# A change to a kernel

A Trainium2 kernel in Tile. Each change is traced through the code before it is run; then its result is given, and at the end why.

## The inputs

From the reference program:

~~~python
D_MODEL = 1024
BATCH = 1
SEQ = 256
DEPTH = 2
CTX_LEN = 256
GRID_W = 64
HEAD_DIM = 64
BRANCH_W = D_MODEL // 2
ATT_HEADS = BRANCH_W // HEAD_DIM
ATT_KV_HEADS = 2
ATT_GROUP = ATT_HEADS // ATT_KV_HEADS
WINDOW = 128
BLOCK = 128
ROPE_BASE = 10000.0
NEG_INF = -1e30
RWKV_HEADS = BRANCH_W // HEAD_DIM
RWKV_W = RWKV_HEADS * HEAD_DIM
W_LORA = 64
A_LORA = 64
G_LORA = 128
DECAY_SCALE = 0.606531
GN_EPS = 64e-5
S5_W = BRANCH_W
S5_GROUP_CH = 16
S5_GROUPS = S5_W // S5_GROUP_CH
S5_STATE = 64
D_FF = 2816
FFN_RES = 0.5
N_BRANCH = 3
N_MOD = 9
ALPHA = (2.0 * DEPTH) ** 0.25
BETA = (8.0 * DEPTH) ** -0.25
LN_EPS = 1e-6
ATT_Q = ATT_HEADS * HEAD_DIM
ATT_KV = ATT_KV_HEADS * HEAD_DIM
ATT_IN = ATT_Q + 2 * ATT_KV
RWKV_IN = 3 * RWKV_W + 2 * W_LORA + A_LORA + G_LORA
N_IN = ATT_IN + RWKV_IN + S5_W + N_BRANCH * D_MODEL
F32 = jnp.float32
kernel_name = 'hybrid_dit_gqa_rwkv7_s5_block'
~~~

## The kernel

This version passes the check below. Parts that the changes do not touch are left out, as marked.

~~~python
import math
from contextlib import ExitStack, nullcontext
import numpy as np
import concourse.bass as bass
import concourse.tile as tile
from concourse import mybir
from concourse._compat import with_exitstack
F32 = mybir.dt.float32
F32R = mybir.dt.float32r
AF = mybir.ActivationFunctionType
ALU = mybir.AluOpType
PSUM = bass.MemoryType.PSUM
DRAM = bass.MemoryType.DRAM
D = 1024
SEQ = 256
DEPTH = 2
DFF = 2816
NF = DFF // 128
ALPHA = (2.0 * DEPTH) ** 0.25
FFN_RES = 0.5
LN_EPS = 1e-6
P = 128
HIGH = 300
EARLY = ("AR", "BK", "bo", "v", "tm", "glo")
class Ctx:
    def __init__(self, ctx, tc):
        self.tc, self.nc = tc, tc.nc
        nc = self.nc
        self.cp = ctx.enter_context(tc.tile_pool(name="consts", bufs=1))
        self.up = ctx.enter_context(tc.tile_pool(name="u", bufs=16))
        self.tp = ctx.enter_context(tc.tile_pool(name="tiny", bufs=2))
        self.dp = ctx.enter_context(tc.tile_pool(name="dram", bufs=1, space=DRAM))
        self.uid = 0
        self.mm = None
    def pool(self, es, name, bufs=1):
        return es.enter_context(self.tc.tile_pool(name=name, bufs=bufs, reuse_waits="tile"))
    def weights(self, es, name, bufs, width=1024):
        self.wp, self.wb, self.wn = self.pool(es, f"w_{name}"), bufs, width
    def pools(self, es, name, slots, wbufs, nacc, width=1024):
        self.psum(es, name, nacc)
        self.sp = self.pool(es, f"s_{name}", slots)
        self.weights(es, name, wbufs, width)
    def psum(self, es, name, nacc, nwide=0):
        self.ps = es.enter_context(self.tc.tile_pool(name=f"ps_{name}", bufs=3, space=PSUM, reuse_waits="tile"))
        self.nacc, self.nwide, self.ntmp = nacc, nwide, 8 - nacc - 2 * nwide
    def wide(self):
        return self.ps.tile([P, 2, 512], F32, name=self.n("pw"), tag="pw", bufs=self.nwide)
    def q(self, tag, bufs):
        return self.qp.tile([P, 512], F32, name=self.n(tag), tag=tag, bufs=bufs)
    def s(self, tag, bufs, dtype=F32):
        pool = self.ep if tag in EARLY else self.sp
        return pool.tile([P, 512], dtype, name=self.n(tag), tag=tag, bufs=bufs)
    def late(self, base):
        return self.sp.tile([P, 512], F32, name=self.n(base), tag="late", bufs=12)
    def load_x(self, src, after=None):
        nc, xt = self.nc, []
        for i in range(4):
            xt.append([self.late("x") for _ in range(2)])
            if src[i] is not None:
                for h in range(2):
                    nc.sync.dma_start(xt[i][h], src[i][:, h * 512:h * 512 + 512])
        return xt
    def uslot(self, dtype=F32R, base="u"):
        return self.up.tile([P, 512], dtype, name=self.n(base), tag="u")
    def n(self, base):
        self.uid += 1
        return f"{base}_{self.uid}"
    def slot(self, dtype=F32, base="s"):
        return self.sp.tile([P, 512], dtype, name=self.n(base), tag="s")
    def big(self, n, base):
        return self.sp.tile([P, n], F32, name=self.n(base), tag=base, bufs=1)
    def acc(self):
        return self.ps.tile([P, 512], F32, name=self.n("acc"), tag="acc", bufs=self.nacc)
    def tmp(self):
        return self.ps.tile([P, 512], F32, name=self.n("pt"), tag="pt", bufs=self.ntmp)
    def split_w(self, src):
        nc = self.nc
        k, n = src.shape[1:]
        raw, hi, lo = (self.wp.tile([P, self.wn], dt, name=self.n(tag), tag=tag, bufs=b)
                       for tag, dt, b in zip(("wr", "wh", "wl"), (F32, F32R, F32R), self.wb))
        nc.sync.dma_start(raw.rearrange("p (k n) -> p k n", k=k), src)
        nc.scalar.copy(hi, raw)
        nc.vector.tensor_tensor(lo, raw, hi.bitcast(F32), ALU.subtract)
        return hi, lo
    def columns(self, w, c, n=P):
        v = w.rearrange("(k p) n -> p k n", p=P)
        out, step = [], self.wn // n
        for k0 in range(0, v.shape[1], step):
            hi, lo = self.split_w(v[:, k0:k0 + step, c:c + n])
            out += [(hi[:, i * n:i * n + n], lo[:, i * n:i * n + n]) for i in range(step)]
        return out
    def mm3(self, ps, wh, wl, xh, xl, first, last):
        nc = self.nc
        with self.tc.issue_after(self.mm) if first and self.mm is not None else nullcontext():
            nc.tensor.matmul(ps, wh, xh, start=first, stop=False)
        nc.tensor.matmul(ps, wh, xl, start=False, stop=False)
        i = nc.tensor.matmul(ps, wl, xh, start=False, stop=last)
        if last:
            self.mm = getattr(i, "ins", i)
    def rsqrt(self, out, var, eps):
        nc = self.nc
        shape = list(out.shape)
        t = self.tp.tile(shape, F32, name=self.n("rs"), tag="rs")
        e = self.tp.tile(shape, F32, name=self.n("re"), tag="re")
        nc.vector.tensor_scalar(t, var, eps, None, ALU.add)
        nc.gpsimd.memset(e, -0.5)
        nc.gpsimd.tensor_tensor(out, t, e, ALU.pow)
def ada(k, w_ada_l, b_ada_l, cond, groups, dst, rows_dram):
    nc = k.nc
    for chunks in groups:
        ps = k.tmp()
        n = len(chunks)
        m = 32 * n
        bt = k.wp.tile([P, 512], F32, name=k.n("mb"), tag="mb", bufs=1)
# ... lines 115 to 117 left out
        for kk in range(8):
            ws = []
            for ci in range(0, n, 2):
                w = k.wp.tile([P, 1024], F32, name=k.n("wa"), tag="wa", bufs=k.wb[3])
# ... lines 122 to 128 left out
        rows = k.wp.tile([P, 512], F32, name=k.n("mrow"), tag="mrow", bufs=1)
# ... lines 130 to 132 left out
        pt = k.tmp()
# ... lines 134 to 139 left out
def ln_stats(k, halves):
    nc = k.nc
    st = k.tp.tile([P, 2, 6], F32, name=k.n("bs"), tag="bs", bufs=4)
    for i, h in enumerate(halves):
        nc.vector.bn_stats(st[:, i, :], h)
    return ln_aggr(k, st)
def ln_aggr(k, st):
    nc = k.nc
    ag = k.tp.tile([P, 2], F32, name=k.n("ag"), tag="ag", bufs=4)
    nc.vector.bn_aggr(ag, st)
    r = k.tp.tile([P, 1], F32, name=k.n("rstd"), tag="rstd", bufs=4)
    k.rsqrt(r, ag[:, 1:2], LN_EPS)
    return ag, r
def modulate_T(k, xt, mods, shift, scale, streams=(0, 1)):
    nc = k.nc
    uh = [k.uslot() for _ in range(8)]
    ul = [k.uslot() for _ in range(8)]
    sc1 = k.tp.tile([P, 2, 8], F32, name=k.n("sc1"), tag="sc1")
    nc.vector.tensor_scalar(sc1, mods[:, :, scale * 8:scale * 8 + 8], 1.0, None, ALU.add)
    for s in streams:
        nrm = []
        for j in range(2):
            t = xt[2 * s + j]
            ag, r = ln_stats(k, t)
            nt = [k.slot(base="nrm") for _ in range(2)]
            for h in range(2):
                nc.vector.tensor_scalar(nt[h], t[h], ag[:, 0:1], r, ALU.subtract, ALU.mult)
            nrm.append(nt)
        for f in range(8):
            pt = k.tmp()
            for j in range(2):
                nc.tensor.transpose(pt[:, j * P:(j + 1) * P], nrm[j][f // 4][:, (f % 4) * P:(f % 4 + 1) * P], k.ident)
            v = k.sp.tile([P, 256], F32, name=k.n("v"), tag="v", bufs=2)
            nc.vector.tensor_scalar(v, pt[:, :256], sc1[:, s, f:f + 1],
                                    mods[:, s, shift * 8 + f:shift * 8 + f + 1], ALU.mult, ALU.add)
            sl = slice(s * 256, s * 256 + 256)
            nc.scalar.copy(uh[f][:, sl], v)
            nc.gpsimd.tensor_tensor(ul[f][:, sl], v, uh[f].bitcast(F32)[:, sl], ALU.subtract)
    return uh, ul
def bcast_rows(k, src_row, base):
    out = []
    for h in range(2):
        t = k.late(base)
        k.nc.scalar.dma_start(t, src_row[h * 512:(h + 1) * 512].rearrange("(o n) -> o n", o=1).broadcast_to([P, 512]))
        out.append(t)
    return out
class Residual:
    def __init__(self, k, xt, gates, g_row, b_row, res):
        self.k, self.xt, self.gates = k, xt, gates
        self.res = res
        self.g = bcast_rows(k, g_row, "g_bc")
        self.b = bcast_rows(k, b_row, "b_bc")
        self.st = {}
    def half(self, i, h, ps):
        k, nc = self.k, self.k.nc
        t = k.slot(base="rt")
        nc.vector.scalar_tensor_tensor(t, ps, self.res, self.gates[i // 2][h], ALU.mult, ALU.mult)
        x = self.xt[i][h]
        nc.vector.scalar_tensor_tensor(x, x, ALPHA, t, ALU.mult, ALU.add)
        if i not in self.st:
            self.st[i] = k.tp.tile([P, 2, 6], F32, name=k.n("rbs"), tag="rbs", bufs=6)
        nc.vector.bn_stats(self.st[i][:, h, :], x)
    def finish(self, i):
        k, nc = self.k, self.k.nc
        ag, r = ln_aggr(k, self.st[i])
        for h in range(2):
            x = self.xt[i][h]
            nc.vector.tensor_scalar(x, x, ag[:, 0:1], r, ALU.subtract, ALU.mult)
            nc.vector.tensor_tensor(x, x, self.g[h], ALU.mult)
            nc.vector.tensor_tensor(x, x, self.b[h], ALU.add)
def ffn(k, side, before, mods, mrows, base, w1, w2, g_row, b_row, u, nstream=2):
    nc = k.nc
    ntok = 256 * nstream
    uh, ul = u
    hh, hl = [], []
    for f in range(NF):
        pss = []
        for part in range(2):
            ws = k.columns(w1, part * DFF + f * P)
            ps = k.acc()
            for kk in range(8):
                k.mm3(ps[:, :ntok], *ws[kk], uh[kk][:, :ntok], ul[kk][:, :ntok], kk == 0, kk == 7)
            pss.append(ps)
        sg = k.slot(base="sg")
        nc.scalar.activation(sg[:, :ntok], pss[0][:, :ntok], AF.Silu)
        nc.vector.tensor_tensor(sg[:, :ntok], sg[:, :ntok], pss[1][:, :ntok], ALU.mult)
        h_hi, h_lo = k.slot(F32R, "hh"), k.slot(F32R, "hl")
        nc.scalar.copy(h_hi[:, :ntok], sg[:, :ntok])
        nc.gpsimd.tensor_tensor(h_lo[:, :ntok], sg[:, :ntok], h_hi.bitcast(F32)[:, :ntok], ALU.subtract)
        hh.append(h_hi)
        hl.append(h_lo)
        side(f)
    xt = before()
    gates = [bcast_rows(k, mrows[s, (base + 2) * D:(base + 3) * D], "gate") for s in range(nstream)]
    r = Residual(k, xt, gates, g_row, b_row, FFN_RES)
    down(k, r, hh, hl, w2, nstream)
    return xt
def down(k, r, hh, hl, w, nstream):
    nc = k.nc
    wv = w.rearrange("(f p) n -> p f n", p=P)
    nf, nt = len(hh), 2 * nstream
    for half in range(2):
        accs = [k.acc() for _ in range(nt)]
        step = k.wn // 512
        for f0 in range(0, nf, step):
            wh, wl = k.split_w(wv[:, f0:f0 + step, half * 512:half * 512 + 512])
            for i in range(nt):
                tk = slice(i * P, (i + 1) * P)
                for j in range(step):
                    f = f0 + j
                    sl = slice(j * 512, j * 512 + 512)
                    first, last = f == 0, f == nf - 1
                    nc.tensor.matmul(accs[i], hh[f][:, tk], wh[:, sl], start=first, stop=False)
                    nc.tensor.matmul(accs[i], hh[f][:, tk], wl[:, sl], start=False, stop=False)
                    nc.tensor.matmul(accs[i], hl[f][:, tk], wh[:, sl], start=False, stop=last)
        for i in range(nt):
            r.half(i, half, accs[i])
            if half:
                r.finish(i)
ATT_IN = 768
DECAY = 0.606531
GN_EPS = 64e-5
C = 64
NCH = 8
PF = dict(mu=0, w0=15, a0=23, kk=27, ka=31, rk=35, gg=39, gb=43, d=47, gl=51)
NPF = 55
def load_pf(k, l, a):
    nc = k.nc
    rows = k.tp.tile([NPF, P], F32, name=k.n("pfr"), tag="pfr", bufs=1)
    v = lambda ap: ap.rearrange("(r p) -> r p", p=P)
    mu = a["rwkv_mu"][l]
    q = [(0, 13, v(mu[0:1664])), (13, 1, v(mu[1664:1792])), (14, 1, v(mu[1728:1856])),
         (15, 8, a["rwkv_w0"][l].rearrange("d (r p) -> (d r) p", p=P)),
         (23, 4, v(a["rwkv_a0"][l])), (27, 4, v(a["rwkv_k_k"][l])), (31, 4, v(a["rwkv_k_a"][l])),
         (35, 4, a["rwkv_r_k"][l].rearrange("(r h) p -> r (h p)", h=2)),
         (39, 4, v(a["rwkv_gn_g"][l])), (43, 4, v(a["rwkv_gn_b"][l])), (47, 4, v(a["s5_d"][l])), (51, 4, v(a["s5_glu_b"][l]))]
    for r, n, ap in q:
        nc.scalar.dma_start(rows[r:r + n, :], ap)
    pt = k.tmp()
    nc.tensor.transpose(pt[:, :NPF], rows, k.ident[:NPF, :NPF])
    pf = k.tp.tile([P, NPF + 19], F32, name=k.n("pf"), tag="pf", bufs=2)
    nc.vector.tensor_copy(pf[:, :NPF], pt[:, :NPF])
    nc.vector.tensor_scalar(pf[:, NPF:NPF + 15], pf[:, 0:15], 0.5, None, ALU.mult)
    nc.vector.tensor_scalar(pf[:, 0:15], pf[:, 0:15], -1.0, 1.0, ALU.mult, ALU.add)
    nc.vector.tensor_scalar(pf[:, NPF + 15:NPF + 19], pf[:, PF["ka"]:PF["ka"] + 4], -1.0, 1.0, ALU.mult, ALU.add)
    return pf
def gemm_T(k, u, w, c, tok=512):
    nc = k.nc
    uh, ul = u
    ws = k.columns(w, c)
    ps = k.acc()
    for kk in range(8):
        k.mm3(ps[:, :tok], *ws[kk], uh[kk][:, :tok], ul[kk][:, :tok], kk == 0, kk == 7)
        if kk % 2 and kk < 7:
            yield tok / 400
    return ps
def shift_mix(k, ps, pf, row, ns=2, tag=None):
    nc = k.nc
    zm = k.qp.tile([P, 2, 258], F32, name=k.n("zm"), tag="zm", bufs=1)
    nc.gpsimd.memset(zm[:, :, 0:1], 0.0)
    nc.gpsimd.memset(zm[:, :, 257:258], 0.0)
    p2 = ps.rearrange("p (s t) -> p s t", s=2)[:, :ns]
    nc.scalar.activation(zm[:, :ns, 1:257], p2, AF.Copy, scale=pf[:, NPF + row:NPF + row + 1])
    o = (k.s if tag[0] in ("v", "glo") else k.q)(*tag)
    o2 = o.rearrange("p (s t) -> p s t", s=2)[:, :ns]
    nc.vector.scalar_tensor_tensor(o2, p2, pf[:, row:row + 1], zm[:, :ns, 0:256], ALU.mult, ALU.add)
    nc.gpsimd.tensor_tensor(o2, o2, zm[:, :ns, 2:258], ALU.add)
    return o
class Rwkv:
    def __init__(self, k, l, a, u, w_in, pf, ctx_out):
        self.k, self.l, self.a, self.u, self.w, self.pf, self.ctx_out = k, l, a, u, w_in, pf, ctx_out
        self.ns = 1 + ctx_out
        self.tok = 256 * self.ns
        self.yd = k.dp.tile([512, 512], F32, name=k.n("rwy"), tag=f"rwy{l}")
    def common(self):
        k, nc, u, pf, tok = self.k, self.k.nc, self.u, self.pf, self.tok
        ps = yield from gemm_T(k, u, self.w, ATT_IN + 1536)
        self.wlo = shift_mix(k, ps, pf, 12, tag=("lo", 2))
        nc.scalar.activation(self.wlo, self.wlo, AF.Tanh)
        ps = yield from gemm_T(k, u, self.w, ATT_IN + 1664)
        self.alo = shift_mix(k, ps, pf, 13, tag=("lo", 2))
        ps = yield from gemm_T(k, u, self.w, ATT_IN + 1728, tok)
        self.glo = shift_mix(k, ps, pf, 14, self.ns, tag=("glo", 1))
        nc.scalar.activation(self.glo[:, :tok], self.glo[:, :tok], AF.Sigmoid)
    def col(self, name, i):
        c = PF[name] + i
        return self.pf[:, c:c + 1]
    def prep(self, p, res):
        k, nc, pf, tok, ns = self.k, self.k.nc, self.pf, self.tok, self.ns
        cs = slice(p * P, (p + 1) * P)
        lw = k.qp.tile([P, 2, P], F32, name=k.n("lw"), tag="lw", bufs=2)
# ... lines 331 to 341 left out
        kk = k.q("kk", 2)
        nc.vector.tensor_scalar(kk, kx, self.col("kk", p), None, ALU.mult)
# ... lines 344 to 347 left out
        nc.scalar.activation(sq, ss, AF.Sqrt, bias=k.eps12)
# ... lines 349 to 353 left out
        nc.scalar.activation(av, pa, AF.Sigmoid, bias=self.col("a0", p))
# ... lines 355 to 365 left out
        AR, BK = [], []
        pc = k.tp.tile([P, 2, NCH], F32, name=k.n("pc"), tag="pc", bufs=2)
        ch = lambda ap: ap.rearrange("p (n c) -> p n c", c=C)
        for d in range(2):
# ... lines 370 to 385 left out
            for st in range(2):
# ... lines 387 to 392 left out
                A, B = k.s("AR", 8), k.s("BK", 4)
# ... lines 394 to 407 left out
        res.update(AR=AR, BK=BK, pc=pc, v=v, bonus=bonus, p=p)
    def front(self, pr):
        k, nc = self.k, self.k.nc
        AR, BK = pr["AR"], pr["BK"]
        G = [[k.sp.tile([P, 8, 128], F32, name=k.n("G"), tag="G", bufs=8) for _ in range(2)] for _ in range(2)]
# ... lines 413 to 426 left out
        sysd = k.dp.tile([2, 16, 64, 64], F32, name=k.n("sysd"), tag="sysd", bufs=2)
# ... lines 428 to 430 left out
        A = k.sp.tile([P, 16, 16], F32, name=k.n("sysA"), tag="sysA", bufs=1)
# ... lines 432 to 435 left out
        T = k.sp.tile([P, 2, 16, 16], F32, name=k.n("sysT"), tag="sysT", bufs=1)
        prd = k.sp.tile([P, 225], F32, name=k.n("sysP"), tag="sysP", bufs=1)
# ... lines 438 to 451 left out
        X0 = k.sp.tile([P, 2, 16, C], F32, name=k.n("X0"), tag="X0", bufs=1)
# ... lines 453 to 455 left out
        for _ in range(4):
            yield 2
    def back(self, pr):
        k, nc = self.k, self.k.nc
        BK, Gv, X0 = pr["BK"], pr["G"], pr["X0"]
        BT, Z = [], []
# ... lines 462 to 505 left out
        def mm(lhs, rhs):
            ps = k.tmp()
            for j in range(8):
                for h in range(2):
                    rows = slice(64 * h, 64 * h + 64)
                    nc.tensor.matmul(ps[rows, j * C:(j + 1) * C], lhs(j, h, rows), rhs[rows, j * C:(j + 1) * C],
                                     start=True, stop=True)
            return ps
        def double(st):
            LT = lambda j, h, rows: Gv(8 * st + j, 1 - h)[rows, 0:64]
# ... lines 516 to 538 left out
    def chain(self, pr):
        k, nc = self.k, self.k.nc
        AR, G = pr["AR"], pr["G"]
        o = pr["o"] = k.s("o", 1)
        S = None
        for st in range(2):
            out = st == 1 or self.ctx_out
            for n in range(4):
                Z = pr["Z"][2 * st + n // 2].rearrange("p (n d h c) -> p n d h c", n=2, d=2, h=2)[:, n % 2]
                BT = lambda d, h: pr["BT"][st][h][:, (2 * n + d) * C:(2 * n + d) * C + C]
# ... lines 549 to 559 left out
                Y = k.sp.tile([P, 128], F32, name=k.n("Y"), tag="Y", bufs=2)
# ... lines 561 to 578 left out
                if not last:
# ... lines 580 to 584 left out
                    Sn = k.sp.tile([P, 128], F32, name=k.n("S"), tag="S", bufs=2)
# ... lines 586 to 611 left out
                S = Sn
                yield 1.5
    def finish(self, pr):
        k, nc, p, n = self.k, self.k.nc, pr["p"], self.tok
        o = pr["o"]
        pm = k.tmp()
        nc.tensor.matmul(pm[:, :n], k.ones_bd, o[:, :n], start=True, stop=True)
        dv = k.s("tm", 2)
        nc.vector.scalar_tensor_tensor(dv[:, :n], pm[:, :n], -1.0 / 64, o[:, :n], ALU.mult, ALU.add)
        nc.scalar.activation(o[:, :n], dv[:, :n], AF.Square)
        pv = k.tmp()
        nc.tensor.matmul(pv[:, :n], k.ones_bd, o[:, :n], start=True, stop=True)
        nc.scalar.activation(o[:, :n], pv[:, :n], AF.Sqrt, bias=k.epsgn, scale=1.0 / 64)
        nc.vector.reciprocal(o[:, :n], o[:, :n])
        nc.vector.tensor_tensor(dv[:, :n], dv[:, :n], o[:, :n], ALU.mult)
        nc.vector.tensor_scalar(dv[:, :n], dv[:, :n], self.col("gg", p), self.col("gb", p), ALU.mult, ALU.add)
        nc.gpsimd.tensor_tensor(dv[:, :n], dv[:, :n], pr["bonus"][:, :n], ALU.add)
        lg = k.sp.tile([P, P], F32, name=k.n("lg"), tag="lg", bufs=1)
        nc.sync.dma_start(lg, self.a["rwkv_g2"][self.l][:, p * P:(p + 1) * P])
        pg = k.tmp()
        nc.tensor.matmul(pg[:, :n], lg, self.glo[:, :n], start=True, stop=True)
        nc.vector.tensor_tensor(dv[:, :n], dv[:, :n], pg[:, :n], ALU.mult)
        nc.sync.dma_start(self.yd[p * P:(p + 1) * P, :n], dv[:, :n])
    def first(self):
        pr = self.pr = [{} for _ in range(4)]
        yield from self.common()
        yield from self.prep(0, pr[0])
        yield from self.front(pr[0])
        for p in range(2):
            yield from both(self.back(pr[p]), self.prep(p + 1, pr[p + 1]))
            yield from both(self.chain(pr[p]), self.front(pr[p + 1]))
            self.finish(pr[p])
            yield
        yield from both(self.back(pr[2]), self.prep(3, pr[3]))
    def last(self):
        pr = self.pr
        yield from both(self.chain(pr[2]), self.front(pr[3]))
        self.finish(pr[2])
        yield from self.back(pr[3])
        yield from self.chain(pr[3])
        self.finish(pr[3])
        yield
def both(a, b):
    for c in a:
        next(b, None)
        yield c
    yield from b
def split_slot(k, v, n=512):
    nc = k.nc
    hi, lo = k.uslot(), k.uslot()
    nc.scalar.copy(hi[:, :n], v[:, :n])
    nc.gpsimd.tensor_tensor(lo[:, :n], v[:, :n], hi.bitcast(F32)[:, :n], ALU.subtract)
    return hi, lo
def rwkv_consts():
    s = np.arange(128)[:, None] % 64
    t = np.arange(64)[None, :]
    gm = np.concatenate([(s < t), (s <= t)], 1)
    m16 = (s // 32 == t // 32) & (s // 16 % 2 == 1) & (t // 16 % 2 == 0)
    m32 = (s >= 32) & (t < 32)
    ob = (np.arange(128)[:, None] // 64 == np.arange(128)[None, :] // 64)
    anti = s + t == 63
    sm = np.broadcast_to((np.arange(512) % 64 != 0)[None, :], (128, 512))
    return [("ident", np.eye(128)), ("gmask", gm), ("m16", m16), ("m32", m32), ("ones_bd", ob), ("anti", anti), ("scanmask", sm)]
def setup_consts(k, arr, table):
    nc = k.nc
    n = arr.shape[1]
    t = k.cp.tile([P, n], F32, name="cst", tag="cst")
# ... lines 679 to 683 left out
    k.eps12 = k.cp.tile([P, 1], F32, name="eps12", tag="eps12")
    nc.vector.memset(k.eps12, 1e-12)
    k.sysr = [k.dp.tile([2, 64, 32, 64], F32, name=f"sysr{i}", tag=f"sysr{i}") for i in range(2)]
    k.epsgn = k.cp.tile([P, 1], F32, name="epsgn", tag="epsgn")
    nc.vector.memset(k.epsgn, GN_EPS)
L5 = 8
TWO_PI_A = 6.28125
TWO_PI_B = 0.0019350051879882812
TWO_PI_C = 3.019916050561733e-07
RND = 12582912.0
def cmul(nc, e, orr, oi, ar, ai, br, bi, t):
    e.tensor_tensor(orr, ar, br, ALU.mult)
    e.tensor_tensor(t, ai, bi, ALU.mult)
    e.tensor_tensor(orr, orr, t, ALU.subtract)
    e.tensor_tensor(oi, ar, bi, ALU.mult)
    e.tensor_tensor(t, ai, br, ALU.mult)
    e.tensor_tensor(oi, oi, t, ALU.add)
SIN_C = (-0.16666666663883212, 0.008333332769329755, -0.00019841086683807944, 2.75364713121978e-06, -2.4080340105632404e-08)
COS_C = (-0.49999999963991615, 0.04166665936941333, -0.0013888651845764064, 2.4774592409462825e-05, -2.6297764843283154e-07)
EXP_C = (0.5000000013514746, 0.16666666719306192, 0.04166646426204711, 0.008333298345011732, 0.0013933726919490616, 0.0001989938983899484)
def horner(V, out, z, cs):
    V.tensor_scalar(out, z, cs[-1], None, ALU.mult)
    for c in cs[-2::-1]:
        V.scalar_tensor_tensor(out, out, c, z, ALU.add, ALU.mult)
def precise_exp(k, out, x, t1, t2, t3):
    V = k.nc.vector
# ... lines 710 to 721 left out
def s5_tables(k, l, a, res):
    nc = k.nc
    tab = k.dp.tile([P, 32, 5, 128], F32, name=k.n("s5tab"), tag=f"s5tab{l}")
    slot = k.late
    half = lambda base: k.late(base)[:, :256]
    nat = slot("s5n")
    n6 = nat.rearrange("p (x c) -> p x c", c=64)
    are, aim, mag, th, t1, t2, lr, li = (n6[:64, i] for i in range(8))
# ... lines 730 to 732 left out
    dt = k.tp.tile([64, 1], F32, name=k.n("dt"), tag="dt")
# ... lines 734 to 736 left out
    V, G = nc.vector, nc.gpsimd
    s1 = [k.tp.tile([64, 1], F32, name=k.n("dts"), tag=f"dts{i}") for i in range(3)]
# ... lines 739 to 771 left out
    pt = k.tmp()
# ... lines 773 to 778 left out
    sc = slot("s5s")
# ... lines 780 to 784 left out
    lo = 1
# ... lines 786 to 812 left out
    CT = []
# ... lines 814 to 818 left out
        pt = k.tmp()
# ... lines 820 to 824 left out
    ed = k.dp.tile([32, 16, 240], F32, name=k.n("s5ed"), tag="s5ed")
    def twice(x, g):
        lhs = k.tp.tile([P, 2, 16], F32, name=k.n("s5l"), tag="l", bufs=6)
        G.tensor_copy(lhs, v3(x)[:, g:g + 1].broadcast_to([P, 2, 16]))
        return lhs.rearrange("p x c -> p (x c)")
    for blk in range(16):
        g0 = blk * 2
        gs = slice(g0, g0 + 2)
        sh = [P, 2, 8, 16]
# ... lines 834 to 846 left out
        nci = k.tp.tile([P, 2, 16], F32, name=k.n("nci"), tag="l", bufs=6)
# ... lines 848 to 870 left out
        ws = [half("s5wi") for _ in range(2)]
# ... lines 872 to 879 left out
        pt = k.tmp()
# ... lines 881 to 889 left out
        last = nc.sync.dma_start(tab[16 * t:16 * t + 16, :, 0, :], ed[:, :, (7 - t) * 16:(7 - t) * 16 + 128].rearrange("g c x -> c g x"))
    res.update(tab=tab, last=last)
    yield
class S5:
    def __init__(self, k, l):
        self.k, self.l = k, l
        self.ud = k.dp.tile([8, 512, 64], F32, name=k.n("s5u"), tag="s5u", bufs=1)
        self.yd = k.dp.tile([8, 512, 64], F32, name=k.n("s5y"), tag="s5y", bufs=1)
    def put_u(self, q, ps):
        k, nc = self.k, self.k.nc
        s = k.q("st", 2)
        nc.scalar.copy(s.rearrange("p (t j) -> p t j", t=8), ps.rearrange("p (j t) -> p t j", t=8))
        nc.sync.dma_start(self.ud[:, q * 128:q * 128 + 128, :].rearrange("t p j -> p t j"), s.rearrange("p (t j) -> p t j", t=8))
    def drive(self, tab):
        k, nc = self.k, self.k.nc
        U = k.big(2048, "s5U")
# ... lines 906 to 911 left out
        for blk in range(4):
            gs = slice(blk * 8, blk * 8 + 8)
            ps = k.wide()
            for x in range(2):
                w = k.qp.tile([P, 1024], F32, name=k.n("s5w"), tag="s5w", bufs=3)
# ... lines 917 to 926 left out
    def states(self):
        k, V, x4 = self.k, self.k.nc.vector, self.x4
        l8 = k.l8[self.l]
        for i in range(1, 64):
            t = k.sp.tile([P, 2, 2, 32], F32, name=k.n("s5st"), tag="s5st", bufs=2)
# ... lines 932 to 938 left out
        for blk in range(4):
            n4 = k.sp.tile([P, 1024], F32, name=k.n("s5N"), tag="s5N", bufs=4).rearrange("p (x g j) -> p x g j", x=2, j=64)
# ... lines 941 to 948 left out
    def read(self, tab):
        k, nc = self.k, self.k.nc
        Y = self.X[:, :2048]
        for blk in range(4):
# ... lines 953 to 955 left out
            for gi in range(8):
                if gi == 0:
                    w = []
                    for i in (0, 3, 4):
                        w.append(k.sp.tile([P, 1024], F32, name=k.n("s5r"), tag="s5r", bufs=4))
# ... lines 961 to 1003 left out
NEG = -8e30
def att_consts():
    d = np.arange(128)
    R = np.zeros((128, 128), np.float32)
# ... lines 1008 to 1018 left out
    q, kk = np.arange(128)[:, None], np.arange(128)[None, :]
# ... lines 1020 to 1022 left out
class Attention:
    def __init__(self, k, l, a, zd, acst, ctx_out):
        self.k, self.l, self.a, self.zd, self.acst, self.ctx_out = k, l, a, zd, acst, ctx_out
        self.yd = k.dp.tile([512, 512], F32, name=k.n("atty"), tag=f"atty{l}")
    def load(self, i, n=512):
        t = self.k.q("attz", 4)
        self.k.nc.sync.dma_start(t[:, :n], self.zd[i * P:(i + 1) * P, :n])
        return t
    def rope(self, t):
        k, nc, cst = self.k, self.k.nc, self.cst
        q = t[:, :256]
        pr = k.wide()[:, 0, :256]
        nc.tensor.matmul(pr, cst["rot"], q, start=True, stop=True)
        s = k.q("rope", 2)
        nc.vector.tensor_tensor(s[:, :256], pr, cst["sin"], ALU.mult)
        nc.gpsimd.tensor_tensor(q, q, cst["cos"], ALU.mult)
        nc.gpsimd.tensor_tensor(q, q, s[:, :256], ALU.add)
    def run(self):
        k, nc, ctx_out, l, a = self.k, self.k.nc, self.ctx_out, self.l, self.a
# ... lines 1042 to 1051 left out
        sk = k.tp.tile([P, 2, 8], F32, name=k.n("sk"), tag="sk")
# ... lines 1053 to 1065 left out
        for p in range(4):
# ... lines 1067 to 1071 left out
            for qt in range(nq):
# ... lines 1073 to 1083 left out
                st = k.tp.tile([P, 4, 2], F32, name=k.n("ast"), tag="ast", bufs=4)
# ... lines 1085 to 1122 left out
        for _ in filler:
            pass
class Merge:
    def __init__(self, k, l, a, gd, tok):
        self.k, self.l, self.a, self.gd, self.tok, self.m = k, l, a, gd, tok, []
    def load(self, yd):
        k = self.k
        for p in range(4):
            t = k.q("yu", 3)
            k.nc.sync.dma_start(t[:, :self.tok], yd[p * P:(p + 1) * P, :self.tok])
            yield t
    def branch(self, b, y):
        k, nc, tok = self.k, self.k.nc, self.tok
        parts = []
# ... lines 1137 to 1139 left out
        first = not self.m
# ... lines 1141 to 1156 left out
def mixer(k, l, a, u, src, mods, mrows, acst, tab, ctx_out, spill):
    nc, tc = k.nc, k.tc
    ns = 1 + ctx_out
    tok = 256 * ns
    w_in = a["w_in"][l]
    zd = k.dp.tile([768, 512], F32, name=k.n("zatt"), tag=f"zatt{l}")
    gd = k.dp.tile([24, P, 512], F32, name=k.n("gates"), tag=f"gates{l}")
    s5 = S5(k, l)
# ... lines 1165 to 1167 left out
    def columns():
        for q in range(4):
            s5.put_u(q, (yield from gemm_T(k, u, w_in, 2624 + q * P)))
        for i in (4, 5, 0, 1, 2, 3):
            n = tok if i < 4 else 512
            ps = yield from gemm_T(k, u, w_in, i * P, n)
            t = k.q("st", 2)
            nc.vector.tensor_copy(t[:, :n], ps[:, :n])
            nc.sync.dma_start(zd[i * P:(i + 1) * P, :n], t[:, :n])
    def gates():
        for i in range(24):
            ps = yield from gemm_T(k, u, w_in, 3136 + i * P, tok)
            t = k.q("st", 2)
            nc.scalar.activation(t[:, :tok], ps[:, :tok], AF.Sigmoid)
            nc.sync.dma_start(gd[i, :, :tok], t[:, :tok])
            yield tok / 400
    def local():
        yield from s5.drive(tab)
        st = s5.states()
        for c in att.run():
            next(st, None)
            next(st, None)
            yield c
        yield from st
        yield from s5.read(tab)
    def project():
        yield from mg.branch(0, mg.load(att.yd))
        ge = s5.gelu(pf)
        yield
        yield from mg.branch(2, s5.glu(a, pf, ge, tok))
# ... lines 1198 to 1216 left out
    with ExitStack() as es:
        k.pools(es, f"mixb{l}", 18, (3, 3, 3), 4, 512)
        k.qp = k.pool(es, f"mrg{l}")
        for _ in mg.branch(1, mg.load(rw.yd)):
            pass
        parts = []
        for t in mg.m:
            hi, lo = (k.sp.tile([P, 512], F32R, name=k.n("mp"), tag="mp", bufs=16) for _ in range(2))
            nc.scalar.copy(hi[:, :tok], t[:, :tok])
            nc.gpsimd.tensor_tensor(lo[:, :tok], t[:, :tok], hi.bitcast(F32)[:, :tok], ALU.subtract)
            parts.append((hi, lo))
        gates_ = [bcast_rows(k, mrows[s, 5 * D:6 * D], "gate") for s in range(ns)]
        xt = k.load_x(src)
        r = Residual(k, xt, gates_, a["ln_g"][l, 1], a["ln_b"][l, 1], 1.0)
        down(k, r, [p[0] for p in parts], [p[1] for p in parts], a["w_out"][l], ns)
        u = modulate_T(k, xt, mods, 6, 7, range(ns))
        spill(xt, 2 * ns)
        return u
W0, W1, W2 = (0.5, 0.5), (0.3, 0.3), (1.0, 1.0)
def full(tc, cst, acst, a, out):
    nc = tc.nc
    with ExitStack() as ctx:
        k = Ctx(ctx, tc)
        setup_consts(k, cst[0], cst[1])
        with tc.tile_pool(name="zero", bufs=1, reuse_waits="tile") as zp:
            z = zp.tile([P, 2048], F32, name="zero", tag="zero")
# ... lines 1243 to 1245 left out
        k.l8 = [k.cp.tile([P, 2, 2, 32], F32, name=f"l8_{i}", tag=f"l8_{i}") for i in range(DEPTH)]
        cond = k.cp.tile([P, 8, 32], F32, name="cond", tag="cond")
        cr = k.cp.tile([P, 8, 2], F32, name="cr", tag="cr")
# ... lines 1249 to 1252 left out
        mods = [k.cp.tile([P, 2, 72], F32, name=f"mods{i}", tag=f"mods{i}") for i in range(DEPTH)]
        mrows = [k.dp.tile([2, 9 * D], F32, name=f"mrows{i}", tag=f"mrows{i}") for i in range(DEPTH)]
        xd = k.dp.tile([4, P, D], F32, name="xd", tag="xd")
        k.pf = [None] * DEPTH
        tabs = [None] * DEPTH
        def ada_all(l, groups):
            return ada(k, a["w_ada"][l], a["b_ada"][l], cond, groups, mods[l], mrows[l])
        def feats(l):
            k.pf[l] = load_pf(k, l, a)
        A_, B_, C_, D_, E_ = [0, 1, 2, 3], [4, 5, 6, 7], [8, 9, 10, 11], [12, 13, 14, 15], [16, 17]
        FB = ((2, 2, 2, 4), (4, 3, 3, 0))
        xin = [a["x"][0, 0:P], a["x"][0, P:2 * P], a["ctx"][0, 0:P], a["ctx"][0, P:2 * P]]
        xdram = [xd[i] for i in range(4)]
        def spill(xt, n):
            for i in range(n):
                for h in range(2):
                    nc.sync.dma_start(xd[i][:, h * 512:h * 512 + 512], xt[i][h])
        u = None
        for l in range(DEPTH):
            ctx_out = l < DEPTH - 1
            with ExitStack() as es:
                k.pools(es, f"ffa{l}", 46, FB[l], 5)
                if l == 0:
                    xt = k.load_x(xin)
                    for _ in ada_all(0, [A_]):
                        pass
                    u = modulate_T(k, xt, mods[l], 0, 1)
                feats(l)
                res = {}
                tg = s5_tables(k, l, a, res)
                ag = ada_all(0, [B_, C_, D_, E_]) if l == 0 else iter(())
                def side(f):
                    next(tg, None)
                    next(ag, None)
                    next(ag, None)
                def before(l=l):
                    for _ in ag:
                        pass
                    for _ in tg:
                        pass
                    tabs[l] = res["tab"]
                    with tc.issue_after(getattr(res["last"], "ins", res["last"])):
                        return k.load_x(xdram if l else xin)
                xt = ffn(k, side, before, mods[l], mrows[l], 0, a["ffn_w_in"][l, 0], a["ffn_w_out"][l, 0], a["ln_g"][l, 0], a["ln_b"][l, 0], u, 2)
                u = modulate_T(k, xt, mods[l], 3, 4)
                spill(xt, 4 if ctx_out else 2)
            src = [xdram[i] if i < 2 or ctx_out else None for i in range(4)]
            u = mixer(k, l, a, u, src, mods[l], mrows[l], acst, tabs[l], ctx_out, spill)
            with ExitStack() as es:
                k.pools(es, f"ffb{l}", 46, FB[l], 5)
                ag = ada_all(1, [A_, B_, C_, D_, E_]) if l == 0 else iter(())
                def side(f):
                    next(ag, None)
                    next(ag, None)
                def before(l=l):
                    for _ in ag:
                        pass
                    return k.load_x(src)
                xt = ffn(k, side, before, mods[l], mrows[l], 6, a["ffn_w_in"][l, 1], a["ffn_w_out"][l, 1], a["ln_g"][l, 2], a["ln_b"][l, 2], u, 1 + ctx_out)
                if ctx_out:
                    u = modulate_T(k, xt, mods[l + 1], 0, 1)
                    spill(xt, 4)
        for i in range(2):
            for h in range(2):
                nc.sync.dma_start(out[i * P:(i + 1) * P, h * 512:h * 512 + 512], xt[i][h])
_INS = ['x', 'c', 'ctx', 'c_ctx', 'w_ada', 'b_ada', 'ln_g', 'ln_b', 'ffn_w_in', 'ffn_w_out', 'w_in', 'attn_sink',
# ... lines 1319 to 1321 left out
def kernel(**inputs):
# ... lines 1323 to 1327 left out
    def put(name, arr):
        arr = np.ascontiguousarray(arr)
        arrays[f"in_{name}_dram"] = arr
        return nc.dram_tensor(f"in_{name}_dram", arr.shape, mybir.dt.from_np(arr.dtype), kind="ExternalInput").ap()
# ... lines 1332 to 1334 left out
    for name, parts in (("cst", rwkv_consts()), ("acst", att_consts())):
        arr = np.concatenate([np.asarray(p, np.float32) for _, p in parts], 1)
        tables.append((put(name, arr), [(n, p.shape[1]) for n, p in parts]))
    out = nc.dram_tensor("out_0_dram", (1, SEQ, D), F32, kind="ExternalOutput").ap()
# ... lines 1339 to 1343 left out
~~~

## The check

Each version is built for the chip and then run in the instruction-level simulator with its race detector on. The run must end, and the outputs must be finite and agree with the reference within bounds. A version can fail by a data race, a semaphore race, a deadlock, NaN or inf, wrong values, a read of memory that it has not written, or a refusal by the build. The simulator fills memory that was never written with NaN and refuses most reads of bytes that still belong to an earlier tile. Tile gives a tile its slot at its first write; tiles of one tag take their slots in the order in which the code first writes them, while other ready work may be reordered; a deadlock over slots is found when the kernel is built. The race detector takes semaphore waits and drains, with what follows from them, as order. Queue order serves between TensorE's matmuls and transposes, except in the row-tile case below; on another engine it does not order a compute instruction's write after an earlier compute instruction's read, whatever the distance. It also counts as data races, when nothing orders them, two engines on one PSUM bank and 32-partition quadrant, reads included; two matmuls from different row tiles of one tiling mode into one bank and quadrant; and two Pool instructions in which different Q7 cores both read or both write the same 16 partitions, the cores being counted from each operand's start partition. A wait on an engine's compute instruction covers its earlier compute instructions. Most reads of SBUF or PSUM bytes last written under another tensor's name are refused, padding included.

## Change 1, to the kernel above

~~~diff
--- before.py
+++ after.py
@@ -97,6 +97,9 @@
         i = nc.tensor.matmul(ps, wl, xh, start=False, stop=last)
         if last:
             self.mm = getattr(i, "ins", i)
+    def sum(self, ps, ws, xs):
+        for i, (w, x) in enumerate(zip(ws, xs)):
+            self.mm3(ps, *w, *x, i == 0, i == len(ws) - 1)
     def rsqrt(self, out, var, eps):
         nc = self.nc
         shape = list(out.shape)
@@ -150,32 +153,34 @@
     r = k.tp.tile([P, 1], F32, name=k.n("rstd"), tag="rstd", bufs=4)
     k.rsqrt(r, ag[:, 1:2], LN_EPS)
     return ag, r
-def modulate_T(k, xt, mods, shift, scale, streams=(0, 1)):
-    nc = k.nc
-    uh = [k.uslot() for _ in range(8)]
-    ul = [k.uslot() for _ in range(8)]
-    sc1 = k.tp.tile([P, 2, 8], F32, name=k.n("sc1"), tag="sc1")
-    nc.vector.tensor_scalar(sc1, mods[:, :, scale * 8:scale * 8 + 8], 1.0, None, ALU.add)
-    for s in streams:
+class Modulate:
+    def __init__(self, k, mods, shift, scale):
+        self.k, self.mods, self.shift = k, mods, shift
+        self.u = [k.uslot() for _ in range(8)], [k.uslot() for _ in range(8)]
+        self.sc1 = k.tp.tile([P, 2, 8], F32, name=k.n("sc1"), tag="sc1")
+        k.nc.vector.tensor_scalar(self.sc1, mods[:, :, scale * 8:scale * 8 + 8], 1.0, None, ALU.add)
+    def stream(self, s, xt):
+        k, nc = self.k, self.k.nc
         nrm = []
-        for j in range(2):
-            t = xt[2 * s + j]
+        for t in xt:
             ag, r = ln_stats(k, t)
+            nb = k.tp.tile([P, 1], F32, name=k.n("nb"), tag="nb", bufs=4)
+            nc.vector.scalar_tensor_tensor(nb, ag[:, 0:1], -1.0, r, ALU.mult, ALU.mult)
             nt = [k.slot(base="nrm") for _ in range(2)]
             for h in range(2):
-                nc.vector.tensor_scalar(nt[h], t[h], ag[:, 0:1], r, ALU.subtract, ALU.mult)
+                nc.scalar.activation(nt[h], t[h], AF.Identity, bias=nb, scale=r)
             nrm.append(nt)
+        sl = slice(s * 256, s * 256 + 256)
         for f in range(8):
             pt = k.tmp()
             for j in range(2):
                 nc.tensor.transpose(pt[:, j * P:(j + 1) * P], nrm[j][f // 4][:, (f % 4) * P:(f % 4 + 1) * P], k.ident)
-            v = k.sp.tile([P, 256], F32, name=k.n("v"), tag="v", bufs=2)
-            nc.vector.tensor_scalar(v, pt[:, :256], sc1[:, s, f:f + 1],
-                                    mods[:, s, shift * 8 + f:shift * 8 + f + 1], ALU.mult, ALU.add)
-            sl = slice(s * 256, s * 256 + 256)
-            nc.scalar.copy(uh[f][:, sl], v)
-            nc.gpsimd.tensor_tensor(ul[f][:, sl], v, uh[f].bitcast(F32)[:, sl], ALU.subtract)
-    return uh, ul
+            hi, lo = self.u[0][f][:, sl], self.u[1][f][:, sl]
+            sc, sh = self.sc1[:, s, f:f + 1], self.mods[:, s, self.shift * 8 + f:self.shift * 8 + f + 1]
+            v = k.sp.tile([P, 256], F32, name=k.n("v"), tag="v", bufs=3)
+            nc.scalar.activation(hi, pt[:, :256], AF.Identity, bias=sh, scale=sc)
+            nc.vector.tensor_scalar(v, pt[:, :256], sc, sh, ALU.mult, ALU.add)
+            nc.gpsimd.tensor_tensor(lo, v, hi.bitcast(F32), ALU.subtract)
 def bcast_rows(k, src_row, base):
     out = []
     for h in range(2):
@@ -204,22 +209,18 @@
         ag, r = ln_aggr(k, self.st[i])
         for h in range(2):
             x = self.xt[i][h]
-            nc.vector.tensor_scalar(x, x, ag[:, 0:1], r, ALU.subtract, ALU.mult)
-            nc.vector.tensor_tensor(x, x, self.g[h], ALU.mult)
-            nc.vector.tensor_tensor(x, x, self.b[h], ALU.add)
-def ffn(k, side, before, mods, mrows, base, w1, w2, g_row, b_row, u, nstream=2):
+            nc.vector.scalar_tensor_tensor(x, x, ag[:, 0:1], self.g[h], ALU.subtract, ALU.mult)
+            nc.vector.scalar_tensor_tensor(x, x, r, self.b[h], ALU.mult, ALU.add)
+def ffn(k, side, before, mods, mrows, base, w1, w2, g_row, b_row, u, close, nstream=2):
     nc = k.nc
     ntok = 256 * nstream
     uh, ul = u
     hh, hl = [], []
     for f in range(NF):
-        pss = []
-        for part in range(2):
-            ws = k.columns(w1, part * DFF + f * P)
-            ps = k.acc()
-            for kk in range(8):
-                k.mm3(ps[:, :ntok], *ws[kk], uh[kk][:, :ntok], ul[kk][:, :ntok], kk == 0, kk == 7)
-            pss.append(ps)
+        ws, pss = [k.columns(w1, part * DFF + f * P) for part in range(2)], [k.acc() for _ in range(2)]
+        for sl in [slice(256 * s, 256 * s + 256) for s in range(nstream)] if f == 0 else [slice(0, ntok)]:
+            for part in range(2):
+                k.sum(pss[part][:, sl], ws[part], [(h[:, sl], l[:, sl]) for h, l in zip(uh, ul)])
         sg = k.slot(base="sg")
         nc.scalar.activation(sg[:, :ntok], pss[0][:, :ntok], AF.Silu)
         nc.vector.tensor_tensor(sg[:, :ntok], sg[:, :ntok], pss[1][:, :ntok], ALU.mult)
@@ -232,30 +233,43 @@
     xt = before()
     gates = [bcast_rows(k, mrows[s, (base + 2) * D:(base + 3) * D], "gate") for s in range(nstream)]
     r = Residual(k, xt, gates, g_row, b_row, FFN_RES)
-    down(k, r, hh, hl, w2, nstream)
-    return xt
-def down(k, r, hh, hl, w, nstream):
+    down(k, r, hh, hl, w2, nstream, close)
+def down(k, r, hh, hl, w, nstream, close):
     nc = k.nc
     wv = w.rearrange("(f p) n -> p f n", p=P)
     nf, nt = len(hh), 2 * nstream
     for half in range(2):
         accs = [k.acc() for _ in range(nt)]
         step = k.wn // 512
-        for f0 in range(0, nf, step):
-            wh, wl = k.split_w(wv[:, f0:f0 + step, half * 512:half * 512 + 512])
+        tiles = [(f, min(step, nf - f)) for f in range(0, nf, step)]
+        def products(ws, f0, n, i):
+            tk = slice(i * P, (i + 1) * P)
+            for j in range(n):
+                f, sl = f0 + j, slice(j * 512, j * 512 + 512)
+                wh, wl = ws[0][:, sl], ws[1][:, sl]
+                nc.tensor.matmul(accs[i], hh[f][:, tk], wh, start=f == 0, stop=False)
+                nc.tensor.matmul(accs[i], hh[f][:, tk], wl, start=False, stop=False)
+                nc.tensor.matmul(accs[i], hl[f][:, tk], wh, start=False, stop=f == nf - 1)
+        load = lambda f, n: k.split_w(wv[:, f:f + n, half * 512:half * 512 + 512])
+        ntail = k.wb[1] if half and nstream > 1 else 0
+        for t in tiles[:len(tiles) - ntail]:
+            ws = load(*t)
             for i in range(nt):
-                tk = slice(i * P, (i + 1) * P)
-                for j in range(step):
-                    f = f0 + j
-                    sl = slice(j * 512, j * 512 + 512)
-                    first, last = f == 0, f == nf - 1
-                    nc.tensor.matmul(accs[i], hh[f][:, tk], wh[:, sl], start=first, stop=False)
-                    nc.tensor.matmul(accs[i], hh[f][:, tk], wl[:, sl], start=False, stop=False)
-                    nc.tensor.matmul(accs[i], hl[f][:, tk], wh[:, sl], start=False, stop=last)
-        for i in range(nt):
-            r.half(i, half, accs[i])
-            if half:
+                products(ws, *t, i)
+        if not half:
+            for i in range(nt):
+                r.half(i, half, accs[i])
+            continue
+        tail = [(load(*t), *t) for t in tiles[len(tiles) - ntail:]]
+        for s in range(nstream):
+            for i in (2 * s, 2 * s + 1):
+                for t in tail:
+                    products(*t, i)
+            for i in (2 * s, 2 * s + 1):
+                r.half(i, half, accs[i])
+            for i in (2 * s, 2 * s + 1):
                 r.finish(i)
+            close(s, r.xt[2 * s:2 * s + 2])
 ATT_IN = 768
 DECAY = 0.606531
 GN_EPS = 64e-5
@@ -1166,7 +1180,14 @@
     mg = Merge(k, l, a, gd, tok)
     pf = k.pf[l]
     def columns():
-        for q in range(4):
+        ws, pss = [k.columns(w_in, 2624 + q * P) for q in range(2)], [k.acc() for _ in range(2)]
+        for sl in (slice(0, 256), slice(256, 512)):
+            for q in range(2):
+                k.sum(pss[q][:, sl], ws[q], [(h[:, sl], l_[:, sl]) for h, l_ in zip(*u)])
+        for q in range(2):
+            s5.put_u(q, pss[q])
+        yield 10
+        for q in range(2, 4):
             s5.put_u(q, (yield from gemm_T(k, u, w_in, 2624 + q * P)))
         for i in (4, 5, 0, 1, 2, 3):
             n = tok if i < 4 else 512
@@ -1228,10 +1249,12 @@
         gates_ = [bcast_rows(k, mrows[s, 5 * D:6 * D], "gate") for s in range(ns)]
         xt = k.load_x(src)
         r = Residual(k, xt, gates_, a["ln_g"][l, 1], a["ln_b"][l, 1], 1.0)
-        down(k, r, [p[0] for p in parts], [p[1] for p in parts], a["w_out"][l], ns)
-        u = modulate_T(k, xt, mods, 6, 7, range(ns))
-        spill(xt, 2 * ns)
-        return u
+        md = Modulate(k, mods, 6, 7)
+        def close(s, x):
+            md.stream(s, x)
+            spill(s, x)
+        down(k, r, [p[0] for p in parts], [p[1] for p in parts], a["w_out"][l], ns, close)
+        return md.u
 W0, W1, W2 = (0.5, 0.5), (0.3, 0.3), (1.0, 1.0)
 def full(tc, cst, acst, a, out):
     nc = tc.nc
@@ -1260,23 +1283,26 @@
         def feats(l):
             k.pf[l] = load_pf(k, l, a)
         A_, B_, C_, D_, E_ = [0, 1, 2, 3], [4, 5, 6, 7], [8, 9, 10, 11], [12, 13, 14, 15], [16, 17]
-        FB = ((2, 2, 2, 4), (4, 3, 3, 0))
+        FB, FW = ((3, 2, 2, 3), (4, 3, 3, 0)), 1024
         xin = [a["x"][0, 0:P], a["x"][0, P:2 * P], a["ctx"][0, 0:P], a["ctx"][0, P:2 * P]]
         xdram = [xd[i] for i in range(4)]
-        def spill(xt, n):
-            for i in range(n):
+        def spill(s, x):
+            for i in range(2):
                 for h in range(2):
-                    nc.sync.dma_start(xd[i][:, h * 512:h * 512 + 512], xt[i][h])
+                    nc.sync.dma_start(xd[2 * s + i][:, h * 512:h * 512 + 512], x[i][h])
         u = None
         for l in range(DEPTH):
             ctx_out = l < DEPTH - 1
             with ExitStack() as es:
-                k.pools(es, f"ffa{l}", 46, FB[l], 5)
+                k.pools(es, f"ffa{l}", 46, FB[l], 5, FW)
                 if l == 0:
                     xt = k.load_x(xin)
                     for _ in ada_all(0, [A_]):
                         pass
-                    u = modulate_T(k, xt, mods[l], 0, 1)
+                    md = Modulate(k, mods[l], 0, 1)
+                    for s in range(2):
+                        md.stream(s, xt[2 * s:2 * s + 2])
+                    u = md.u
                 feats(l)
                 res = {}
                 tg = s5_tables(k, l, a, res)
@@ -1293,13 +1319,18 @@
                     tabs[l] = res["tab"]
                     with tc.issue_after(getattr(res["last"], "ins", res["last"])):
                         return k.load_x(xdram if l else xin)
-                xt = ffn(k, side, before, mods[l], mrows[l], 0, a["ffn_w_in"][l, 0], a["ffn_w_out"][l, 0], a["ln_g"][l, 0], a["ln_b"][l, 0], u, 2)
-                u = modulate_T(k, xt, mods[l], 3, 4)
-                spill(xt, 4 if ctx_out else 2)
+                def close(s, x, l=l):
+                    if s == 0:
+                        close.md = Modulate(k, mods[l], 3, 4)
+                    close.md.stream(s, x)
+                    if s == 0 or l < DEPTH - 1:
+                        spill(s, x)
+                ffn(k, side, before, mods[l], mrows[l], 0, a["ffn_w_in"][l, 0], a["ffn_w_out"][l, 0], a["ln_g"][l, 0], a["ln_b"][l, 0], u, close)
+                u = close.md.u
             src = [xdram[i] if i < 2 or ctx_out else None for i in range(4)]
             u = mixer(k, l, a, u, src, mods[l], mrows[l], acst, tabs[l], ctx_out, spill)
             with ExitStack() as es:
-                k.pools(es, f"ffb{l}", 46, FB[l], 5)
+                k.pools(es, f"ffb{l}", 46, FB[l], 5, FW)
                 ag = ada_all(1, [A_, B_, C_, D_, E_]) if l == 0 else iter(())
                 def side(f):
                     next(ag, None)
@@ -1308,13 +1339,19 @@
                     for _ in ag:
                         pass
                     return k.load_x(src)
-                xt = ffn(k, side, before, mods[l], mrows[l], 6, a["ffn_w_in"][l, 1], a["ffn_w_out"][l, 1], a["ln_g"][l, 2], a["ln_b"][l, 2], u, 1 + ctx_out)
+                def close(s, x, l=l):
+                    if l < DEPTH - 1:
+                        if s == 0:
+                            close.md = Modulate(k, mods[l + 1], 0, 1)
+                        close.md.stream(s, x)
+                        spill(s, x)
+                    else:
+                        for i in range(2):
+                            for h in range(2):
+                                nc.sync.dma_start(out[i * P:(i + 1) * P, h * 512:h * 512 + 512], x[i][h])
+                ffn(k, side, before, mods[l], mrows[l], 6, a["ffn_w_in"][l, 1], a["ffn_w_out"][l, 1], a["ln_g"][l, 2], a["ln_b"][l, 2], u, close, 1 + ctx_out)
                 if ctx_out:
-                    u = modulate_T(k, xt, mods[l + 1], 0, 1)
-                    spill(xt, 4)
-        for i in range(2):
-            for h in range(2):
-                nc.sync.dma_start(out[i * P:(i + 1) * P, h * 512:h * 512 + 512], xt[i][h])
+                    u = close.md.u
 _INS = ['x', 'c', 'ctx', 'c_ctx', 'w_ada', 'b_ada', 'ln_g', 'ln_b', 'ffn_w_in', 'ffn_w_out', 'w_in', 'attn_sink',
         'rwkv_mu', 'rwkv_w0', 'rwkv_w2', 'rwkv_a0', 'rwkv_a2', 'rwkv_g2', 'rwkv_k_k', 'rwkv_k_a', 'rwkv_r_k',
         'rwkv_gn_g', 'rwkv_gn_b', 's5_a_re', 's5_a_im', 's5_log_step', 's5_b_re', 's5_b_im', 's5_c_re', 's5_c_im',
~~~

### Trace

1. Hunks in order.
 - `sum`: wraps `mm3` over a list, on one PSUM range.
 - `Modulate`: 16 `u` tiles and `sc1`, a new tiny tag `nb` (4 bufs), normalisation and `hi` on ScalarE, `v` from 2 to 3 bufs, four `nrm` tiles of tag `s` per stream.
 - `Residual.finish`: two `scalar_tensor_tensor` per half.
 - `ffn`: both parts' weights and accs first; at `f == 0` one chain per stream and part.
 - `down`: in half 1 the last `k.wb[1]` weight tiles are kept and used stream by stream, with `half`, `finish` and `close` per stream.
 - Mixer `columns`: q = 0 and 1 share a two-stream loop. End of mixer: `close` with `md.stream` and `spill`.
 - `full`: `FB[0]` from (2,2,2,4) to (3,2,2,3), `spill(s, x)`, and the `close` functions.

2. `sum` on a shared bank. Can a start on columns 256:512 spoil columns 0:256? For `f == 0` the order is s0/part0, s0/part1, s1/part0, s1/part1. Each chain's first matmul sits under `issue_after(self.mm)`, the previous chain's last. The s0/part0 chain has therefore stopped before s1/part0 starts. `start` clears bits and keeps data, as the Trainium skill's PSUM page says, so the finished columns stay. The sums are right.

3. ffn weights at width 1024: `step = 1024 // 128 = 8`, one wh and one wl tile per `columns` call, two live at once. `FB[0]` gives 2 of each and `FB[1]` gives 3. Accs: 2 of 5. Enough. `wa` with 3 bufs serves the two tiles that `range(0, 4, 2)` makes.

4. `Modulate` arithmetic. ScalarE computes `func(scale*in + bias)`: `nb = (mean * -1) * r`, so `r*x - mean*r` is the old normalisation. `hi` is the same affine rounded to F32R, and `v` on VectorE is full fp32. `lo = v - hi` still completes the pair, whatever small rounding separates the engines. ScalarE reads PSUM and SBUF legally, and GpSimd's subtraction touches only `v`, `hi` and `lo`, all SBUF. `hi` and `lo` are 256-column slices: `sl` is 0:256, then 256:512.

5. `finish`: `(x - mean) * g`, then `* r + b`. This equals `((x - mean) * r) * g + b`. Operands are SBUF and [P,1] scalars. Correct values.

6. Space in ffa0, in bytes per partition: s 46*2048 = 94208; late 12*2048 = 24576; v 3072; weights 10*4096 = 40960; mb and mrow 4096; u 32768. Sum 199680. Printed constants: 4352 + 64 + 1024 + 1024 + 64 + 1152 = 7680, making 207360. Printed tiny tags, padded to 32 bytes, come to about 3840, making 211200 of about 212,800. Growth is 1024 for `v` and 128 for `nb`. The printed tiles fit with about 1,600 to spare; unseen tags cannot be added.

7. `down`, loops by hand for ffa0: nf = 22, step = 2, tiles (0,2)..(20,2), 11 in all. Half 0 has `ntail = 0` and runs all 11, then four `half` calls. Half 1 has `ntail = 2`: 9 tiles (f 0..17) for all four i, then a tail of (18,2) and (20,2). Two wh and two wl stay live, which is exactly the bufs. Each i gets start at f = 0 and stop at f = 21. For nstream 1, `tiles[:11 - 0]` runs all and `tail` is empty. Indices are sound.

8. Tag `s`: do the four `nrm` tiles of stream 0 find room while the tail's hh and hl are held? After the 9 tiles, f 0..17 are free of readers, so 36 of 44 are released. 46 - 8 leaves 38. Room by count is ample. The order of first writes within the tag is another matter, taken up in step 10.

9. Tag `late`, bufs=12. `before()` calls `load_x`: 8 tiles. The gates call `bcast_rows` per stream: 2*2 = 4 tiles, total 12. `self.g` adds 2 and `self.b` adds 2, so tiles 13 to 16 need slots from earlier ones. Who releases, and when?
 - `gates[0][0]` is last read by `half(1, 0)`, and `gates[1][0]` by `half(3, 0)`. Both belong to half 0, so their slots go to g[0] and g[1].
 - `gates[0][1]` is last read by `half(1, 1)`. It gives b[0] a slot in half 1.
 - `gates[1][1]` is last read by `half(3, 1)`. It is the candidate for b[1].
 - An xt tile is released only after `finish`, the stream's reads and the spill.
 In the old code each `half(i, 1)` took its `rt` tile ahead of every `nrm`, and no `half` needed a `finish`. So `half(3, 1)` could go ahead of the waiting `finish(0)`, and b[1] got its slot.

10. The same in the new code, ffa0, half 1, s = 0. `half(0,1)` and `half(1,1)` run and b[0] gets its slot. `finish(0)` with h = 0 can run. With h = 1 it reads `self.b[1]`, which has no slot. Could an xt slot serve instead? `x[0][0]` is still read by stream 0's `activation(nt[0], t[0], ..., scale=r)`. There `r` comes from `ln_stats` over both halves, so it needs `x[0][1]`, and thus b[1]. `x[1][0]` is bound likewise through `x[1][1]`. The tiles of i = 2 and 3 are bound by their own `finish`, which also reads b[1] at h = 1. Only `half(3,1)` can free the slot.

11. Can `half(3,1)` run early? Its matmuls are in the s = 1 tail. They use loaded weights and other accs, so TensorE work may be scheduled past the waiting transposes. Its first act, though, is `t = k.slot(base="rt")` with a write, in tag `s`. `close(0, ...)` comes before it in the code and writes four `nrm` tiles in that same tag `s`. First writes of one tag keep code order, so `rt` for i = 2 and 3 must follow stream 0's `nrm`. Those `nrm` tiles need finished `x[0][1]`, which needs b[1]. The ring is: b[1] DMA → slot of `gates[1][1]` → `half(3,1)` → its `rt` tile → `nrm` of stream 0 → `finish(0)` h = 1 → b[1]. Free `s` slots (step 8) do not break it, because the order binds and not the count.

12. The printed places with the same shape: ffb0 and the layer-0 end of the mixer also hold 8 + 4 + 4 late tiles with two streams. ffa1 has nstream 2, 8 + 4 + 4 tiles and a close that calls `md.stream`. The one-stream calls have only 2 gate tiles, and their `half` calls all precede `close`. The first place met is ffa0.

13. Mixer `columns` keeps two weight columns and two accs live. Its pool sizes stand in left-out lines, so whether they suffice is open. Spills: `xd[2*s + i]` matches the old rows, and layer 1's ffa spills only s = 0 as before. The output store runs once, at s = 0 in layer 1, with `x` being `xt[0:2]`. All of these hold.

14. Weighing: arithmetic, PSUM flags, indices and printed space hold. The slot ring of steps 9 to 11 does not depend on timing, since it follows from `bufs=12`, 16 late tiles and one tag shared by `nrm` and `rt`. The expectation is a deadlock over slots, found while building the first FFN's down projection.

Verdict before the run: it deadlocks (chance of passing: 10 in 100).

### Result

The version deadlocked.

~~~text
DeadlockException: Deadlock detected!
Tile b_bc_852_3651 (needed by I-3652, InstDMACopy from kernel.py::188) is waiting for a slot of tag 'late' of pool 's_ffa0' (bufs=12); all of that tag's slots are held by b_bc_851_3649, g_bc_849_3645, g_bc_850_3647, gate_848_3643, x_837_3621, x_838_3622, x_839_3625, x_840_3626, x_841_3629, x_842_3630, x_843_3633, x_844_3634.
Tile re_999_4497 (needed by I-4499, InstMemset from kernel.py::109) is waiting for a slot of tag 're' of pool 'tiny' (bufs=2); all of that tag's slots are held by re_966_4374, re_974_4391.
Tile zm_1422_6846 (needed by I-6847, InstMemset from kernel.py::313) is waiting for a slot of tag 'zm' of pool 'prep0' (bufs=1); all of that tag's slots are held by zm_1413_6795.
Tile lw_1737_8440 (needed by I-8441, InstDMACopy from kernel.py::345) is waiting for a slot of tag 'lw' of pool 'prep0' (bufs=2); all of that tag's slots are held by lw_1434_6907, lw_1533_7360.
If the tiles on a line above must be live at the same time, raise bufs= for their tag or give some of them another tag.
  line 1376, in kernel: with _tile.TileContext(nc) as tc:
~~~

## Trying a fix

Steps 9 to 11 found it. On the message's first line `b_bc_852_3651` is b[1], `gate_848_3643` is `gates[1][1]`, and the eight `x`, two `g_bc` and `b_bc_851_3649` complete the 12 held slots. The repair must take `rt` out of tag `s`, at every `half`.

~~~diff
--- before.py
+++ after.py
@@ -198,8 +198,7 @@
     def half(self, i, h, ps):
         k, nc = self.k, self.k.nc
-        t = k.slot(base="rt")
-        nc.vector.scalar_tensor_tensor(t, ps, self.res, self.gates[i // 2][h], ALU.mult, ALU.mult)
+        nc.vector.scalar_tensor_tensor(ps, ps, self.res, self.gates[i // 2][h], ALU.mult, ALU.mult)
         x = self.xt[i][h]
-        nc.vector.scalar_tensor_tensor(x, x, ALPHA, t, ALU.mult, ALU.add)
+        nc.vector.scalar_tensor_tensor(x, x, ALPHA, ps, ALU.mult, ALU.add)
         if i not in self.st:
             self.st[i] = k.tp.tile([P, 2, 6], F32, name=k.n("rbs"), tag="rbs", bufs=6)
~~~

The product stays in its fp32 PSUM accumulator, so `half(3, 1)` waits only for tail matmuls with loaded weights, frees `gates[1][1]`, and b[1] gets its slot while stream 0 waits. Each instruction has one PSUM input, and the next group's start overwrites the bank. SBUF does not grow; each accumulator is held for one more VectorE read. The remaining risk is a second slot ring behind this one, chiefly the mixer's `columns`, whose pool sizes are not printed. Chance of passing: 77 in 100.

The patched version deadlocked.

~~~text
DeadlockException: Deadlock detected!
Tile zm_1414_6838 (needed by I-6839, InstMemset from kernel.py::312) is waiting for a slot of tag 'zm' of pool 'prep0' (bufs=1); all of that tag's slots are held by zm_1405_6787.
Tile lw_1729_8432 (needed by I-8433, InstDMACopy from kernel.py::344) is waiting for a slot of tag 'lw' of pool 'prep0' (bufs=2); all of that tag's slots are held by lw_1426_6899, lw_1525_7352.
Tile re_2519_12261 (needed by I-12263, InstMemset from kernel.py::109) is waiting for a slot of tag 're' of pool 'tiny' (bufs=2); all of that tag's slots are held by re_2510_12234, re_2514_12246.
Tile wh_1043_4642 (needed by I-4645, InstTensorCopy from kernel.py::82) is waiting for a slot of tag 'wh' of pool 'w_mix0' (bufs=3); all of that tag's slots are held by wh_1034_4624, wh_1037_4630, wh_1040_4636.
[cut]
~~~

### A second try, on top of the first

The `late` lines are gone, so the first ring is cured and one it hid shows. The message is cut, but its `wh` line has `wh_1043_4642` waiting for a slot of `w_mix0` (bufs=3) held by `wh_1034`, `wh_1037` and `wh_1040`. A `split_w` takes three names, so these are four calls in a row. `zm_1405` to `zm_1414` fits two calls per column, likely width 512. The mixer's `columns` therefore loads four `wh` tiles. q=0's two are read again by s1/q0, which `issue_after` puts behind s0/q1. That chain needs the fourth tile, and its third is held too: a ring. The repair must finish both streams of one column before the next, holding two tiles. `ffn` at `f == 0` holds two of 2 or 3, and the mixer's `down` tail three of 3.

~~~diff
--- before.py
+++ after.py
@@ -1180,10 +1180,9 @@
     pf = k.pf[l]
     def columns():
-        ws, pss = [k.columns(w_in, 2624 + q * P) for q in range(2)], [k.acc() for _ in range(2)]
-        for sl in (slice(0, 256), slice(256, 512)):
-            for q in range(2):
-                k.sum(pss[q][:, sl], ws[q], [(h[:, sl], l_[:, sl]) for h, l_ in zip(*u)])
         for q in range(2):
-            s5.put_u(q, pss[q])
+            ws, ps = k.columns(w_in, 2624 + q * P), k.acc()
+            for sl in (slice(0, 256), slice(256, 512)):
+                k.sum(ps[:, sl], ws, [(h[:, sl], l_[:, sl]) for h, l_ in zip(*u)])
+            s5.put_u(q, ps)
         yield 10
         for q in range(2, 4):
~~~

Each of the two columns keeps its stream-by-stream chains and holds two `wh` tiles of 3. The third slot takes the next column's first tile, and its second waits only for s1 of the column before. One accumulator is filled at a time. The `zm`, `lw` and `re` lines look like work waiting behind this ring. Open are the unprinted buffer count of `wl`, likely 3 too, and a later fault behind the cut message. Chance of passing: 77 in 100.

The patched version passed the check.

The pass confirms both rings; no chip ran the patched version. The patch cures the fault for the check, and `down` keeps its stream order. Given up is the mixer's pairing: s0/q1 now follows s1/q0, so it also waits for stream 1. "The repair must take `rt` out of tag `s`" is too strong: `half(2, 1)` and `half(3, 1)`, the two half-1 readers of `gates[1][1]`, placed with their tail matmuls before `close(0, ...)` would also open the ring. "The repair must finish both streams of one column before the next" is too strong as well: four buffers each for `wh` and `wl` would also open the second ring, if they fit, and would keep the pairing. Neither was run. Width 512 and `wl`'s count stay guesses at left-out lines.

## Why change 1 failed

The deciding rule is the check's: tiles of one tag get their slots at their first writes, in code order. A tile early in that order must therefore not depend on work that itself waits for a later tile of the tag. The old `down` was safe with the same 16 `late` tiles, because every `half(i, 1)` came before any `nrm` tile. The `s` link, which the message does not name, is borne out: with `rt` gone from that tag, the waiting `re` tile moved from `re_999_4497` to `re_2519_12261`. With two buffers and first writes in code order, that means the statistics of stream 0 in the first FFN got through. The missing `late` line alone would not show this, since the second message is cut.

The second ring follows from the count and `issue_after`. A tile read by two chains is held until the second chain, so every tile that a chain between them reads and a later chain reads again must have a slot as well. The old `gemm_T` ran one chain over all tokens per column, and each weight tile became free as that chain passed it.

On a chip. The build stops while the instructions are being ordered, so no program exists and nothing reaches a chip.

The trace in hindsight. Steps 9 to 11 decided the first deadlock, and the runs bear out the order in tag `s` that step 11 gives. The places of step 12 were built in the patched version and passed with the same cure. Step 6 left unseen tiny tags open; the patched version adds no SBUF tile and fits. Step 13 left the mixer's pool sizes open, and that is where the second deadlock lay: the message gives 3 buffers for `wh`, too few for two columns held across two streams. The verdict was right, but its ring was not the only one. Step 3 relied partly on left-out lines of `ada` for `wa`.

To carry over. When a loop is reordered so that one stream is finished and consumed before another stream's last reads, list the tiles of each oversubscribed tag and find which late reader frees the slot the early finish needs. Then check whether that reader must first write a tile behind the early consumer's tiles in some shared tag. Count as well the weight tiles that a second pass over the streams keeps live, against their buffers.
